# A change to a kernel

A Trainium2 kernel in raw Bass. Each change is traced through the code before it is run; then its result is given, and at the end why.

## The inputs

From the reference program:

~~~python
D_MODEL = 1024
BATCH = 1
SEQ = 512
DEPTH = 2
DEC_BATCH = 8
DEC_SEQ = 4
PAST_LEN = 1024
PAGE_SIZE = 128
R_HEADS = 4
R_DK = 128
R_DV = 256
R_CHUNK = 128
R_QK = R_HEADS * R_DK
R_V = R_HEADS * R_DV
M_HEADS = 8
M_DH = 64
M_W = M_HEADS * M_DH
M_BLOCK = 256
M_TOPK = 3
M_QBLOCK = 128
ROPE_THETA = 10000.0
D_FF = -(-8 * D_MODEL // (3 * 256)) * 256
IN_WIDTH = 2 * R_QK + 2 * R_V + 3 * M_W + 2 * D_MODEL
NORM_EPS = 1e-6
kernel_name = "hybrid_retention_moba_decoder_step"
_drawn_inputs = setup_inputs
def setup_inputs(seed: int = 0) -> dict:
    key = jax.random.key(seed)
    ks = jax.random.split(key, 18)
    f32 = jnp.float32
    n_pages = PAST_LEN // PAGE_SIZE
    n_pool = (DEC_BATCH * n_pages * 5) // 4
    def nrm(k, shape, scale):
        return jax.random.normal(k, shape, f32) * scale
    perm = jax.random.permutation(ks[5], n_pool)[: DEC_BATCH * n_pages]
    return {
        "x_prompt": nrm(ks[0], (BATCH, SEQ, D_MODEL), 1.0),
        "x_sample": nrm(ks[1], (DEC_BATCH, DEC_SEQ, D_MODEL), 1.0),
        "cache_k": nrm(ks[2], (DEPTH, n_pool, PAGE_SIZE, M_HEADS, M_DH), 1.0),
        "cache_v": nrm(ks[3], (DEPTH, n_pool, PAGE_SIZE, M_HEADS, M_DH), 1.0),
        "state_ret": nrm(ks[4], (DEPTH, DEC_BATCH, R_HEADS, R_DK, R_DV), 1.0),
        "page_table": perm.reshape(DEC_BATCH, n_pages).astype(jnp.int32),
        "g_mix": 1.0 + nrm(ks[6], (DEPTH, D_MODEL), 0.02),
        "w_in": nrm(ks[7], (DEPTH, D_MODEL, IN_WIDTH), D_MODEL ** -0.5),
        "w_br_ret": nrm(ks[8], (DEPTH, R_V, D_MODEL), R_V ** -0.5),
        "w_br_att": nrm(ks[9], (DEPTH, M_W, D_MODEL), M_W ** -0.5),
        "w_out": nrm(ks[10], (DEPTH, D_MODEL, D_MODEL), D_MODEL ** -0.5),
        "g_ffn": 1.0 + nrm(ks[11], (DEPTH, D_MODEL), 0.02),
        "w_gu": nrm(ks[12], (DEPTH, D_MODEL, 2 * D_FF), D_MODEL ** -0.5),
        "w_down": nrm(ks[13], (DEPTH, D_FF, D_MODEL), D_FF ** -0.5),
        "g_final": 1.0 + nrm(ks[14], (D_MODEL,), 0.02),
    }
def setup_inputs(seed=0):
    import zlib
    import numpy as np
    out = dict(_drawn_inputs(seed))
    spreads = {}
    factors = {'g_ffn': 2.758, 'g_final': 2.861}
    for name, (base, spread) in spreads.items():
        noise = np.random.default_rng([zlib.crc32(name.encode()), seed]).standard_normal(out[name].shape)
        drawn = base * np.exp(spread * noise) if base else spread * noise
        out[name] = __import__('jax').numpy.asarray(drawn.astype(out[name].dtype))
    for name, factor in factors.items():
        out[name] = (out[name] * factor).astype(out[name].dtype)
    return out
~~~

## The kernel

This version passes the check below. Parts that the changes do not touch are left out, as marked.

~~~python
from contextlib import ExitStack, contextmanager
import numpy as np
import concourse.bass as bass
from concourse import mybir
F32 = mybir.dt.float32
F32R = mybir.dt.float32r
I32 = mybir.dt.int32
ALU = mybir.AluOpType
ACT = mybir.ActivationFunctionType
AX = mybir.AxisListType.X
P = 128
D_MODEL, SEQ, DEPTH = 1024, 512, 2
# ... lines 13 to 17 left out
NS = DEC_B * DEC_L
N = SEQ + NS
HALF = N // 2
KT = D_MODEL // P
FT = D_FF // P
TT = SEQ // P + 1
# ... lines 24 to 29 left out
UC = 256
# ... lines 31 to 42 left out
NF = FT - NQ
# ... lines 44 to 56 left out
U0, T0, _u, _t = {}, {}, 0, 1
for _n, _a, _b in PHASES:
    U0[_n], T0[_n] = _u, _t
    _u, _t = _u + _a, _t + _b
NU, NT = _u, _t - 1
NX = 4 * KT + NF
X0 = {"rg": KT, "br_ret": 2 * KT, "out": 3 * KT, "fin": 4 * KT, "dn": 4 * KT + NF}
S0N = {"br_att": 0, "rg": KT, "br_ret": 2 * KT, "gu": 3 * KT}
# ... lines 65 to 71 stand in the diff
            ("sinm", TT * 32), ("causal", P), ("kdec", 4), ("kdecs", 1), ("own", NG * NS), ("headm", 8),
            ("sel", 16), ("seqm", 8), ("qds", 128), ("decs", NS), ("rank", 4)]
# ... lines 74 to 118 left out
        self.eng, self.sem, self.base, self.n = eng, sem, 0, 0
# ... lines 120 to 144 left out
def build(nc, x_prompt, x_sample, cache_k, cache_v, state_ret, page_table, g_mix, w_in, w_br_ret, w_br_att,
# ... lines 146 to 149 left out
    def at(name, shape, dt=F32, off=None):
        size = 4 * int(np.prod(shape[1:]))
        if off is None:
            off, top[0] = top[0], top[0] + (size + 31) // 32 * 32
        assert off + size <= 229344, (name, off + size)
        return nc.alloc_sbuf_tensor_at(name, shape, dt, offset=off)
    def sem(name):
        return ctx.enter_context(nc.semaphore(name))
# ... lines 158 to 160 left out
    MVP, KSO, RKP, RVP = XT[:, 0, 0:SEQ], XT[0:NS, 1, 0:SEQ], XT[:, 2, 0:SEQ], XT[:, 3:5, 0:SEQ]
    XTD = nc.dram_tensor("x_kept", [P, KT, N], F32)
    XHOFF = top[0]
    XH, XL = at("XH", [P, KT, N], F32R), at("XL", [P, KT, N], F32R)
    RAW = at("RAW", [P, 2, 8 * UC])
    WHOFF = top[0]
    WH, WL = at("WH", [P, 2, 8 * UC], F32R), at("WL", [P, 2, 8 * UC], F32R)
# ... lines 168 to 170 left out
    GT = at("GT", [P, 40])
    TOP_RSTDB = top[0]
    RSTDB = at("RSTDB", [P, N])
    EAOFF = top[0]
    assert EAOFF == TOP_RSTDB + 4 * N
    EA = at("EA", [P, 2, N])
    EB = at("EB", [P, 2, N])
    SM = at("SM", [P, 96])
    RT, RTK, VAR = SM[:, 0:5], SM[:, 5:10], SM[:, 10:15]
    NM, RSUM, RINV = SM[:, 20:24], SM[:, 36:40], SM[:, 92:96]
# ... lines 181 to 206 left out
    CH = at("CH", [P, 16, 512], F32R, WHOFF)
# ... lines 208 to 216 left out
    GREG = R1 + 32 * N
    RK = at("RK", [P, TT - 1, 512], F32, GREG)
# ... lines 219 to 221 left out
    RQ = at("RQ", [P, TT, 512], F32, GREG + TT * 6144)
    ROT = at("ROT", [P, KT, N], F32, GREG + TT * 6144)
    MH, ML = at("MH", [P, KT, N], F32R, GREG + TT * 6144), at("ML", [P, KT, N], F32R, GREG)
    ROREG = GREG + TT * 6144 + 4 * KT * N
    RTT = at("RTT", [P, KT, N], F32, ROREG)
    ROH, ROL = at("ROH", [P, KT, N], F32R, ROREG), at("ROL", [P, KT, N], F32R, R1)
    QUADS = 4 * HK * HALF
    XR, SL = at("XR", [P, KT, N], F32, GREG + 8 * N), at("SL", [P, KT, N], F32R, GREG + 8 * N)
# ... lines 230 to 236 stand in the diff
    S0 = at("S0", [P, 4, 4, 256], F32, GREG + TT * 2048)
    ST = at("ST", [P, 4, 256], F32, ROREG + 4 * KT * N)
    SGATE = at("SGATE", [P, KT, NS], F32, ROREG + 4 * KT * N + 4096)
    MT = at("MT", [P, 8, SEQ], F32, GREG)
    QK = at("QK", [P, TT, 1024], F32, GREG + 20480)
    PR = at("PR", [P, 3, 2, 512], F32, GREG + 20480)
# ... lines 243 to 258 left out
    PS = ctx.enter_context(nc.psum_tensor("PS", [P, 8, 512], F32))
# ... lines 260 to 269 left out
    landed = [sem("landed0"), sem("landed1")]
    hi_ready, lo_ready = sem("hi_ready"), sem("lo_ready")
    tile_done, tile_free = sem("tile_done"), sem("tile_free")
# ... lines 273 to 290 left out
        sem(s) for s in ("stk_ready", "xs_kept", "xn_ready", "own_done", "own_act", "rs_done", "rvs_ready"))
    kd_ready, in_done, in_masked, o_done, st_done, st_ready = (
        sem(s) for s in ("kd_ready", "in_done", "in_masked", "o_done", "st_done", "st_ready"))
    ssq_ready, var_ready, rms_ready, o_scaled, ot_done, ot_act, ot_dve = (
        sem(s) for s in ("ssq_ready", "var_ready", "rms_ready", "o_scaled", "ot_done", "ot_act", "ot_dve"))
    s0_in = [sem(f"s0_in{i}") for i in range(4)]
    sn_out = [sem(f"sn_out{i}") for i in range(4)]
    qm_ready, km_ready, ss_done, sn_ready, so_done = (sem(s) for s in ("qm_ready", "km_ready", "ss_done", "sn_ready", "so_done"))
    hi_rot, rot_gated = sem("hi_rot"), sem("rot_gated")
    xt_kept, xt_back = sem("xt_kept"), [sem(f"xt_back{i}") for i in range(4)]
    sig_done, val_ready, hi_val = sem("sig_done"), sem("val_ready"), sem("hi_val")
# ... lines 302 to 304 left out
    landed_up = [sem("landed_up0"), sem("landed_up1")]
    ha_ready, la_ready, h12_ready, l12_ready = (sem(s) for s in ("ha_ready", "la_ready", "h12_ready", "l12_ready"))
# ... lines 307 to 313 stand in the diff
    block = ctx.enter_context(nc.Block())
    def w_chunks(j):
        return {"12": 0, "11": 1, "21": 2, "22": 3} if j else {"12": 0, "21": 1, "22": 2, "11": 3}
    def raw_chunks(j):
        return RAW[:, j, :].rearrange("p (q c) -> p q c", q=4)
    def raw_t12(j):
        return raw_chunks(j)[:, 1:4:2] if j else raw_chunks(j)[:, 2:4]
    def raw_t34(j):
        return raw_chunks(j)[:, 0:3:2] if j else raw_chunks(j)[:, 0:2]
    def a_part(s, low):
        if s == 0:
            return EARLY0[low][:]
        if s == 2:
            return EARLY2[:, 3 * low:3 * low + 3]
        first = 0 if s == 1 else 2 * (s % 2)
        return CH[:, 8 * low + first:8 * low + first + 3]
    def t12(s, low):
# ... lines 331 to 342 stand in the diff
        return V0N["gu"] + (f if f < NC else NC + STEP_OF[f])
    def x_quad(src, r, c):
        return src[:, r * HK:(r + 1) * HK, c * HALF:(c + 1) * HALF]
# ... lines 346 to 354 left out
        slot, before = (r - V_STEP) % 3, (r - V_STEP) // 3
# ... lines 356 to 378 left out
    def pages(eng, lay, seqs, arrived, between=None):
# ... lines 380 to 396 left out
    def _(sp):
# ... lines 398 to 401 left out
        for lay in range(DEPTH):
            def unit(u, slot, parts):
                hold(sp, lo_ready, lay * NU + u + 1)
                if isinstance(u, int) and 2 <= u < U0["br_att"] + 2:
                    hold(sp, tile_done, lay * NT + T0["mqk"] + (u - 2) * TT + {2: ORDERS["mqk"].index(TT - 1), U0["rqk"] + 2: ORDERS["rqk"].index(TT - 1)}.get(u, 0) + 1)
                for dst, src in parts:
                    sp.dma_start(dst, src).then_inc(landed[slot], 16)
            def rows(w, k0, k):
                return w[bass.ds(lay, 1), k0 * P:(k0 + k) * P, :].rearrange("o (k p) c -> p (o k) c", p=P)
            def full(u, slot, w, k, col):
                dst = RAW[:, slot, 0:k * UC].rearrange("p (k c) -> p k c", c=UC)
                h = k // 2
                unit(u, slot, [(dst[:, 0:h], rows(w, 0, h)[:, :, bass.ds(col, UC)]),
                               (dst[:, h:k], rows(w, h, h)[:, :, bass.ds(col, UC)])])
# ... lines 416 to 422 left out
            sp.dma_start(XTD.ap()[:, :, SEQ:N], XN).then_inc(xs_kept, 16)
            hold(sp, tile_done, lay * NT + T0["mqk"] + 1)
            sp.dma_start(CL[:], consts_layer).then_inc(cl_in, 16)
            for j in range(2):
                full(U0["mqk"] + 2 + j, j, w_in, KT, C_MQ + (2 + j) * UC)
                if j == 0:
                    sp.dma_start(XTD.ap()[:, :, 0:SEQ], XT[:, :, 0:SEQ]).then_inc(xt_kept, 16)
# ... lines 430 to 433 left out
            def next_unit(r):
                for at_r, name, j, col in ((2, "rqk", 2, C_RQ), (6, "rqk", 3, C_RQ), (11, "rv", 0, C_RV),
                                           (14, "rv", 1, C_RV), (20, "rv", 2, C_RV), (23, "rv", 3, C_RV),
                                           (27, "br_att", 0, C_GA)):
                    if r == at_r:
                        full(U0[name] + j, j % 2, w_in, KT, col + j * UC)
            sp.wait_ge(ptab_in, 16)
            pages(sp, lay, (0, 1), page_in, next_unit)
            full(U0["br_att"] + 1, 1, w_br_att, 4, 0)
            for i in range(1, 4):
# ... lines 444 to 464 stand in the diff
                src = rows(w_gu, 0, KT)
                unit(U0["gp"] + f, f % 2, [(dst[:, :, 0:P], src[:, :, f * P:(f + 1) * P]),
                                           (dst[:, :, P:UC], src[:, :, D_FF + f * P:D_FF + (f + 1) * P])])
            for s, (kind, f, i) in enumerate(STEPS):
                j = s % 2
                dst, at_c = raw_chunks(j), w_chunks(j)
# ... lines 471 to 479 left out
                for name in ("21", "12"):
                    d, c = quad(name)
                    sp.dma_start(d, c).then_inc(landed_up[j], 16)
            for i in range(4):
                dst = RAW[:, i % 2, 0:NF * UC].rearrange("p (k c) -> p k c", c=UC)
                src = rows(w_down, NQ, NF)[:, :, i * UC:(i + 1) * UC]
                unit(U0["dn"] + i, i % 2, [(dst[:, 0:NF // 2], src[:, 0:NF // 2]), (dst[:, NF // 2:], src[:, NF // 2:])])
        sp.wait_ge(lo_ready, DEPTH * NU + 1)
        for h in range(2):
            sp.dma_start(RAW[:, 0, h * 4 * UC:(h + 1) * 4 * UC].rearrange("p (k c) -> p k c", c=UC),
                         w_in[0, h * 4 * P:(h + 1) * 4 * P, 0:UC].rearrange("(k p) c -> p k c", p=P))\
                .then_inc(landed[0], 16)
        for t in range(TT):
            sp.wait_ge(y_act, t + 1)
            sp.wait_ge(y_dve, t + 1)
            n = ROWS[t]
            dst = y_prompt[0, t * P:(t + 1) * P, :] if t < TT - 1 else y_sample.rearrange("b l d -> (b l) d")
            sp.dma_start(dst, YO[0:n, t, :]).then_inc(y_out, 16)
        sp.wait_ge(y_out, 16 * TT)
    @block.gpsimd
    def _(pool):
        pool.memset(MHALF, -0.5).then_inc(mhalf_set, 1)
        pool.wait_ge(mhalf_set, 1)
        pool.memset(SM[:, 89:90], 0.0).then_inc(tile_done, 1)
# ... lines 504 to 510 left out
        for lay in range(DEPTH):
# ... lines 512 to 522 left out
            pages(pool, lay, (2, 3), page_in_b)
# ... lines 524 to 529 stand in the diff
                    load_state(3)
# ... lines 531 to 533 left out
                    for b in range(DEC_B):
                        hold(pool, sn_ready, lay * 8 + b + 1)
                        pool.dma_start(state_sample[bass.ds(lay, 1), b].rearrange("o h k v -> k (o h) v"),
                                       S0[:, b % 4]).then_inc(sn_out[b % 4], 16)
# ... lines 538 to 554 stand in the diff
                    hold(pool, xt_back[k - 4], lay * 32 + 16)
                pool.dma_start(XT[:, k, :], XTD.ap()[:, k, :]).then_inc(xt_back[k % 4], 16)
# ... lines 557 to 572 left out
    def _(pe):
# ... lines 574 to 595 left out
        for m in range(KT):
# ... lines 597 to 604 left out
            for t, n in enumerate(ROWS):
                bank = (2 * m + (t == TT - 1)) % 8
                dst = PS[:, bank, t * P:(t + 1) * P] if t < TT - 1 else PS[:, bank, 0:NS]
                last = pe.transpose(dst, XIN[0:n, t, m * P:(m + 1) * P], IDENT[0:n, 0:n])
            last.then_inc(xt_done, 1)
        x, kk = (XH, XL), list(range(KT))
        for lay in range(DEPTH):
            def split_ready(u):
                pe.wait_ge(lo_ready, lay * NU + u + 1 + 2)
# ... lines 614 to 689 left out
            def feature_tile(tile, pair, slot, cols, c0, kts, rhs, first=True, final=True, part=None,
                             depth=4):
                wh = WH[:, slot, 0:len(kts) * cols].rearrange("p (k c) -> p k c", c=cols)
                wl = WL[:, slot, 0:len(kts) * cols].rearrange("p (k c) -> p k c", c=cols)
                hi, lo = rhs
                if first:
                    pe.wait_ge(tile_free, lay * NT + tile + 3 - depth)
                for i, k in enumerate(kts):
                    if part is not None and k not in part:
                        continue
                    for a, w, x in ((0, wh, hi), (1, wh, lo), (2, wl, hi)):
                        for h in range(2):
                            block = x[k] if isinstance(x, list) else x[:, k, :]
                            last = pe.matmul(PS[:, 2 * pair + h, 0:HALF], w[:, i, c0:c0 + P],
                                             block[:, h * HALF:(h + 1) * HALF],
                                             start=first and i == 0 and a == 0,
                                             stop=final and i == len(kts) - 1 and a == 2)
                if final:
                    last.then_inc(tile_done, 1)
                return last
# ... lines 710 to 718 left out
            def unit2(u, slot, tile, kts, rhs):
                split_ready(u)
                feature_tile(tile, 2 * slot, slot, UC, 0, kts, rhs)
                feature_tile(tile + 1, 2 * slot + 1, slot, UC, P, kts, rhs)
# ... lines 723 to 990 left out
            for b in range(DEC_B):
# ... lines 992 to 1006 left out
                last.then_inc(ss_done, 1)
# ... lines 1008 to 1012 left out
            feature_tile(T0["br_ret"], 0, 0, UC, 0, kk, x, depth=1)
# ... lines 1014 to 1018 left out
            feature_tile(T0["br_ret"] + 1, 1, 0, UC, P, kk, x)
            pe.wait_ge(tile_free, lay * NT + T0["br_ret"] + 2)
            pe.wait_ge(ot_act, lay * 5 + 5)
            pe.wait_ge(ot_dve, lay * 5 + 5)
# ... lines 1023 to 1034 stand in the diff
                    if n in (1, 4, 7):
                        r, c = {1: (0, 0), 4: (1, 0), 7: (1, 1)}[n]
                        return x[low][:, r * HK + k, c * HALF:(c + 1) * HALF]
                    i = {2: 1, 3: 2, 5: 3, 6: 4}[n]
                    r, c = {1: (1, 1), 2: (0, 0), 3: (0, 1), 4: (1, 0)}[i]
                    return SL[:, r * HK + k, c * HALF:(c + 1) * HALF] if low else SH[i - 1][:, k, :]
                def product(n, w, bank, start=False):
                    if g == 0 and n in (2, 3, 5, 6):
                        pe.wait_ge(xs_lo, lay * 4 + {2: 1, 3: 2, 5: 3, 6: 4}[n])
                    wh, wl = (v.rearrange("p (k c) -> p k c", c=P) for v in w)
                    for k in range(HK):
                        for m, (a, low) in enumerate(((wh, 0), (wh, 1), (wl, 0))):
                            last = pe.matmul(PS[:, bank, 0:HALF], a[:, k, :], moving(n, k, low),
# ... lines 1048 to 1078 stand in the diff
                else:
                    unit2(U0["out"] + j, j, T0["out"] + 2 * j, kk, (MH, ML))
            with pe.Fori(1, 2) as i:
                for j in range(2):
                    unit2(U0["out"] + 2 * i + j, j, T0["out"] + 4 * i + 2 * j, kk, (MH, ML))
# ... lines 1084 to 1093 left out
            def gate_read(s):
                if s >= 0 and STEPS[s][0] == "g":
                    pe.wait_ge(sig_done, lay * NSIG + S0N["gu"] + STEPS[s][1] + 1)
            def seven(s):
                kind, f, i = STEPS[s]
                j = s % 2
                at_c = w_chunks(j)
                c_bank, a_bank, f_bank = 4 * j, 4 * j + 1, 4 * j + 2
                a_hi, a_lo = a_part(s, 0), a_part(s, 1)
                t1, t2 = (0, 1) if j else (1, 0)
                def a_chunk(name):
                    return a_hi[:, at_c[name] - 1, :], a_lo[:, at_c[name] - 1, :]
                def t_chunk(pair, n):
                    return pair(s, 0)[:, n, :], pair(s, 1)[:, n, :]
# ... lines 1108 to 1111 left out
                def product(n, w, bank, start=False):
                    if s == 0:
                        pe.wait_ge(q_lo, lay * 7 + n)
                    wh, wl = (v.rearrange("p (k c) -> p k c", c=P) for v in w)
                    for k in range(HK):
                        for m, (a, low) in enumerate(((wh, 0), (wh, 1), (wl, 0))):
                            last = pe.matmul(PS[:, bank, 0:HALF], a[:, k, :], moving(n - 1, k, low),
                                             start=start and k == m == 0, stop=k == HK - 1 and m == 2,
                                             skip_group_check=not start)
                    return last
# ... lines 1122 to 1171 left out
    def _(act):
# ... lines 1173 to 1196 left out
        for lay in range(DEPTH):
            def split(u, slot, n, prev):
                act.wait_ge(landed[slot], (lay * NU // 2 + u // 2 + 1) * 32 if isinstance(u, int)
                            else lay * (NU * 16) + u * 16 + (32 - 16 * slot))
                act.wait_ge(*prev)
                act.activation(WH[:, slot, 0:n], RAW[:, slot, 0:n], ACT.Copy).then_inc(hi_ready, 1)
# ... lines 1203 to 1205 left out
            def done(tile):
                act.wait_ge(tile_done, lay * NT + tile + 1)
# ... lines 1208 to 1378 left out
            def sig(tile, dst, src, e):
                act.wait_ge(tile_free, lay * NT + tile + 3)
                act.activation(EB[:, dst, :], EA[:, src, :], ACT.Sigmoid).then_inc(sig_done, 1)
# ... lines 1382 to 1390 left out
            def gate_tile(k):
                sig(k + T0["rg"], k % 2, k % 2, k)
                act.wait_ge(val_ready, lay * NVAL + k + (V0N["rg"] + 1))
                act.activation(ROH[:, k, 0:SEQ], ROT[:, k, 0:SEQ], ACT.Copy).then_inc(hi_val, 1)
# ... lines 1395 to 1402 left out
            act.activation(QM[:, 0, :], PS[:, 5, 0:256], ACT.Copy, scale=RRS[:, 0:1]).then_inc(o_scaled, 1)
            ahead("br_ret", 0, 0, 2)
            act.wait_ge(ot_done, lay * 5 + 5)
            act.activation(ROT[:, 0:8:2, SEQ:N], PS[:, 4, 0:P].rearrange("p (h c) -> p h c", c=NS),
                           ACT.Copy).then_inc(ot_act, 1)
# ... lines 1408 to 1497 stand in the diff
                    for m in range(2):
# ... lines 1499 to 1501 left out
            def silu(f):
                act.wait_ge(tile_free, lay * NT + T0["gp"] + 2 * f + 3)
                act.activation(EB[:, 0, :], EA[:, 0, :], ACT.Silu).then_inc(sig_done, 1)
            def hidden_high(f):
                act.wait_ge(val_ready, lay * NVAL + value_at(f) + 1)
# ... lines 1507 to 1510 left out
                if f % 2 == 0:
                    act.activation(KQ[:, k, 0, 0, :], EA[:, 1, 0:HALF], ACT.Copy).then_inc(hq_hi, 1)
# ... lines 1513 to 1515 left out
            def step_done(s):
                act.wait_ge(tile_done, lay * NT + T0["sv"] + 2 * s + 2)
            def unit_done(f):
                act.wait_ge(tile_done, lay * NT + T0["gp"] + 2 * f + 2)
# ... lines 1520 to 1525 left out
            def a_high(s):
                j = s % 2
                act.wait_ge(landed[j], (lay * NU + U0["sv"] + s) * 16 + (32 - 16 * j))
# ... lines 1529 to 1592 left out
            for k in range(KT):
                xg = act.activation(XF[:, k, :], XT[:, k, :], ACT.Copy,
                                    scale=GT[:, bass.ds(8 * lay + (k + 16), 1)])
# ... lines 1596 to 1631 left out
        for t, n in enumerate(ROWS):
            act.wait_ge(tr_done, DEPTH * 16 + t + 1)
            act.activation(YO[0:n, t, 0:512], PS[0:n, out_pair(t), :], ACT.Copy,
                           scale=RT[0:n, t:t + 1]).then_inc(y_act, 1)
    @block.vector
    def _(dve):
        own = Order(dve, dve_own)
        pair = [PS[:, 2 * p:2 * p + 2, 0:HALF] for p in range(4)]
        def halves(a):
            return a.rearrange("p (h c) -> p h c", h=2)
        RB = halves(RSTDB[:])
# ... lines 1643 to 1685 left out
        for lay in range(DEPTH):
            own.base, own.n = lay * LAYER_MARKS + start, 0
            def split(u, slot, n):
                dve.wait_ge(hi_ready, lay * NU + u + 1)
                dve.tensor_tensor(WL[:, slot, 0:n], RAW[:, slot, 0:n], WH[:, slot, 0:n].bitcast(F32),
                                  ALU.subtract).then_inc(lo_ready, 1)
# ... lines 1692 to 1899 left out
            def done(tile):
                dve.wait_ge(tile_done, lay * NT + tile + 1)
# ... lines 1902 to 1950 left out
            def gated(k):
# ... lines 1952 to 1956 left out
                dve.tensor_tensor(ROT[:, k, 0:SEQ], EA[:, m, 0:SEQ], ROT[:, k, 0:SEQ], ALU.mult).then_inc(val_ready, 1)
# ... lines 1958 to 1961 left out
            for b in range(DEC_B):
                gate_scaled(b)
                dve.wait_ge(ss_done, lay * 8 + b + 1)
# ... lines 1965 to 1987 left out
            dve.tensor_tensor(ROL[:, :, SEQ:N], ROT[:, :, SEQ:N], ROH[:, :, SEQ:N].bitcast(F32), ALU.subtract)\
                .then_inc(x_lo, KT)
# ... lines 1990 to 1995 stand in the diff
            def x_low(n, r, c):
                dve.wait_ge(xs_hi, lay * 4 + n)
                dve.tensor_tensor(x_quad(SL, r, c), x_quad(XR, r, c), SH[n - 1][:].bitcast(F32), ALU.subtract)\
# ... lines 1999 to 2088 stand in the diff
                    dve.wait_ge(*back)
                x = XT[:, bass.ds(k, 1), :]
                v = x.rearrange("p o (h c) -> p (o h) c", h=2)
                old = v if back is not None else halves(XP[:, k, :])
                dve.tensor_tensor(v, old, pair[p], ALU.add).then_inc(tile_free, 1)
# ... lines 2094 to 2104 left out
            def valued(f):
                dve.wait_ge(val_ready, lay * NVAL + value_at(f) + 1)
# ... lines 2107 to 2165 left out
            def w_sums(s):
                r, c = raw_chunks(s % 2), w_chunks(s % 2)
                n = lay * (4 * NSU) + 4 * s
                b11, b12, b21, b22 = (r[:, c[q], :] for q in ("11", "12", "21", "22"))
# ... lines 2170 to 2336 left out
~~~

## The check

Each version is built for the chip and then run in the instruction-level simulator with its race detector on. The run must end, and the outputs must be finite and agree with the reference within bounds. A version can fail by a data race, a semaphore race, a deadlock, NaN or inf, wrong values, a read of memory that it has not written, or a refusal by the build. The simulator fills memory that was never written with NaN and refuses most reads of bytes that still belong to an earlier tile.

## Change 1, to the kernel above

~~~diff
--- before.py
+++ after.py
@@ -65,7 +65,8 @@
 V0N = {"rg": 0, "br_ret": KT, "gu": 2 * KT}
 NSIG, NVAL = 3 * KT + FT, 2 * KT + NC + NSU
 NPAIR = NQ // 2
-NGR = 3
+NPL = 1
+NGR = 4 - NPL
 HK = KT // 2
 C_MQ, C_MV, C_RQ, C_RV, C_RG, C_GR, C_GA = 3072, 4096, 0, 1024, 2048, 4608, 5632
 CA_PARTS = [("dect", 4 * P), ("qdt", 4 * P), ("cosr", TT * 64), ("sinr", TT * 64), ("cosm", TT * 32),
@@ -230,7 +231,7 @@
     SH = [at(f"SH{n}", [P, HK, HALF], F32R, o) for n, o in
           enumerate((GREG + 40 * N, GREG + 40 * N + QUADS, R0, R0 + QUADS), 1)]
     assert 40 * N + 2 * QUADS <= TT * 6144 and 2 * QUADS <= 4 * NCA
-    SG = at("SG", [P, KT, N], F32, GREG + TT * 6144)
+    UP = at("UP", [P, N], F32, GREG + TT * 6144 + 4 * N * (KT - 1))
     T12G = at("T12G", [P, 2, 512], F32R, ROREG + 4 * KT * N)
     QM = at("QM", [P, 4, 256], F32, GREG)
     KM = at("KM", [P, DEC_B, P], F32, GREG + 4096)
@@ -307,7 +308,7 @@
     w_sum, prod, copied = sem("w_sum"), sem("prod"), sem("copied")
     xr_in, xr_scaled = [sem(f"xr_in{i}") for i in range(4)], sem("xr_scaled")
     xs_sum, xs_hi, xs_lo = sem("xs_sum"), sem("xs_hi"), sem("xs_lo")
-    landed_gr = [sem("landed_gr0"), sem("landed_gr1")]
+    landed_gr = sem("landed_gr")
     gr_ha, gr_la, gr_sum, gr_h12, gr_l12 = (sem(n) for n in ("gr_ha", "gr_la", "gr_sum", "gr_h12", "gr_l12"))
     gr_prod, gr_copied, gr_up = sem("gr_prod"), sem("gr_copied"), sem("gr_up")
     half_hi, half_lo = sem("half_hi"), sem("half_lo")
@@ -331,12 +332,12 @@
         return FIRST12[low][:] if s == 0 else CH[:, 8 * low + 5:8 * low + 7]
     def t34(s, low):
         return FIRST34[low][:] if s == 0 else CH[:, 7:16:8] if low else T34H[:]
-    def gr_a(g, low):
-        return CH[:, 8 * low + 2 * (g % 2):8 * low + 2 * (g % 2) + 3]
-    def gr_t12(g, low):
-        return T12G[:] if not low else CH[:, 13:15] if g else CH[:, 3:12:8]
+    def gr_a(low):
+        return CH[:, 8 * low:8 * low + 3]
+    def gr_t12(low):
+        return CH[:, 3:12:8] if low else T12G[:]
     def gr_t34(low):
-        return CH[:, 7:16:8] if low else CH[:, 5:7]
+        return CH[:, 8 * low + 6:8 * low + 8]
     def value_of(f):
         return VB[:, 0:2, :].rearrange("p a c -> p (a c)") if f % 2 else EA[:, 1, :]
     def value_at(f):
@@ -444,21 +445,21 @@
                 full(U0["br_att"] + 2 * i, 0, w_in, KT, C_GA + i * UC)
                 full(U0["br_att"] + 2 * i + 1, 1, w_br_att, 4, i * UC)
             run("rg", w_in, C_RG, 2)
-            full(U0["br_ret"], 0, w_in, KT, C_GR)
-            full(U0["br_ret"] + 1, 1, w_br_ret, KT, 0)
-            for g in range(NGR):
-                dst, at_c = raw_chunks(g % 2), w_chunks(g % 2)
+            for i in range(4):
+                dst, at_c = raw_chunks(0), w_chunks(0)
                 def gr_quad(name):
                     r, c = int(name[0]) - 1, int(name[1]) - 1
-                    col = C_GR + (g + 1) * UC + c * P
+                    col = C_GR + i * UC + c * P
                     return (dst[:, at_c[name], :].rearrange("p (k c) -> p k c", c=P),
                             rows(w_in, r * HK, HK)[:, :, col:col + P])
-                unit(U0["br_ret"] + 2 + g, g % 2, [gr_quad("11"), gr_quad("22")])
-                for name in ("21", "12"):
-                    d, c = gr_quad(name)
-                    sp.dma_start(d, c).then_inc(landed_gr[g % 2], 16)
-            for i in range(1, 4):
-                full(U0["br_ret"] + 4 + i, i % 2, w_br_ret, KT, i * UC)
+                if i < NPL:
+                    full(U0["br_ret"] + 2 * i, 0, w_in, KT, C_GR + i * UC)
+                else:
+                    unit(U0["br_ret"] + 2 * i, 0, [gr_quad("11"), gr_quad("22")])
+                    for name in ("21", "12"):
+                        d, c = gr_quad(name)
+                        sp.dma_start(d, c).then_inc(landed_gr, 16)
+                full(U0["br_ret"] + 2 * i + 1, 1, w_br_ret, KT, i * UC)
             run("out", w_out, 0, 2)
             for f in range(NC):
                 dst = RAW[:, f % 2, :].rearrange("p (k c) -> p k c", c=UC)
@@ -524,6 +525,10 @@
             def load_state(b):
                 pool.dma_start(S0[:, b % 4], state_ret[bass.ds(lay, 1), b].rearrange("o h k v -> k (o h) v"))\
                     .then_inc(s0_in[b % 4], 16)
+            def load_x(i):
+                if i:
+                    pool.wait_ge(sn_out[i - 1], lay * 32 + 32)
+                pool.dma_start(XR[:, 2 * i:2 * i + 2, :], XTD.ap()[:, 2 * i:2 * i + 2, :]).then_inc(xr_in[i], 16)
             for c in range(TT):
                 if c == TT - 1:
                     hold(pool, ot_done, lay * 5 + 4)
@@ -538,17 +543,17 @@
                         if 1 <= b < 5:
                             hold(pool, sn_out[b - 1], lay * 32 + 16)
                             load_state(b + 3)
+                    pool.wait_ge(ss_done, lay * 8 + 8)
+                    load_x(0)
+                    load_x(1)
                 hold(pool, var_ready, lay * 5 + c + 1)
                 w = 4 if c < TT - 1 else 1
                 pool.tensor_tensor(RRS[:, 0:w], RMS[:, 0:w], MHALF[:, 0:w], ALU.pow).then_inc(rms_ready, 1)
                 if 1 <= c < TT - 1:
                     hold(pool, ot_done, lay * 5 + c)
                     load_state(c - 1)
-            pool.wait_ge(ss_done, lay * 8 + 8)
-            for i in range(4):
-                if i:
-                    pool.wait_ge(sn_out[i - 1], lay * 32 + 32)
-                pool.dma_start(XR[:, 2 * i:2 * i + 2, :], XTD.ap()[:, 2 * i:2 * i + 2, :]).then_inc(xr_in[i], 16)
+            load_x(2)
+            load_x(3)
             for k in range(KT):
                 hold(pool, x_lo, lay * NX + X0["br_ret"] + k + 1)
                 if k >= 4:
@@ -1023,12 +1028,11 @@
             pe.wait_ge(x_lo, lay * NX + X0["rg"] + KT)
             unit2(U0["br_ret"] + 1, 1, T0["br_ret"] + 2, kk, (ROH, ROL))
             def gr_seven(g):
-                tile, j = T0["br_ret"] + 4 + 2 * g, g % 2
-                at_c = w_chunks(j)
-                c_bank, a_bank, f_bank = 4 * j, 4 * j + 1, 4 * j + 2
-                t1, t2 = (0, 1) if j else (1, 0)
+                u, tile = U0["br_ret"] + 2 * (NPL + g), T0["br_ret"] + 4 * (NPL + g)
+                at_c = w_chunks(0)
+                c_bank, a_bank, f_bank = 0, 1, 2
                 def a_chunk(name):
-                    return [gr_a(g, low)[:, at_c[name] - 1, :] for low in range(2)]
+                    return [gr_a(low)[:, at_c[name] - 1, :] for low in range(2)]
                 def t_chunk(pair, n):
                     return [t[:, n, :] for t in pair]
                 def moving(n, k, low):
@@ -1048,31 +1052,36 @@
                                              start=start and k == m == 0, stop=k == HK - 1 and m == 2,
                                              skip_group_check=not start)
                     return last
-                pair12, pair34 = [gr_t12(g, low) for low in range(2)], [gr_t34(low) for low in range(2)]
+                pair12, pair34 = [gr_t12(low) for low in range(2)], [gr_t34(low) for low in range(2)]
                 pe.wait_ge(gr_la, lay * NGR + g + 1)
                 pe.wait_ge(tile_free, lay * NT + tile)
                 product(1, a_chunk("11"), a_bank, start=True).then_inc(gr_prod, 1)
                 pe.wait_ge(gr_l12, lay * NGR + g + 1)
-                product(2, t_chunk(pair12, t1), f_bank, start=True).then_inc(gr_prod, 1)
+                product(2, t_chunk(pair12, 1), f_bank, start=True).then_inc(gr_prod, 1)
                 pe.wait_ge(gr_copied, lay * (4 * NGR) + 4 * g + 1)
-                product(3, t_chunk(pair12, t2), a_bank).then_inc(gr_prod, 1)
+                product(3, t_chunk(pair12, 0), a_bank).then_inc(gr_prod, 1)
                 product(4, a_chunk("21"), c_bank).then_inc(gr_prod, 1)
-                split_ready(U0["br_ret"] + 2 + g)
+                split_ready(u)
                 pe.wait_ge(gr_copied, lay * (4 * NGR) + 4 * g + 3)
                 product(5, t_chunk(pair34, 0), a_bank).then_inc(gr_prod, 1)
                 product(6, a_chunk("22"), f_bank).then_inc(gr_prod, 1)
                 pe.wait_ge(gr_copied, lay * (4 * NGR) + 4 * g + 4)
                 product(7, t_chunk(pair34, 1), a_bank).then_inc(tile_done, 2)
-            for g in range(NGR):
-                gr_seven(g)
-            pe.wait_ge(half_lo, lay + 1)
-            for m in range(2):
-                feature_tile(T0["br_ret"] + 10 + m, 2 + m, 1, UC, m * P, kk, (ROH, ROL), final=False, part=kk[:4])
-            split_ready(U0["br_ret"] + 5)
-            for m in range(2):
-                feature_tile(T0["br_ret"] + 10 + m, 2 + m, 1, UC, m * P, kk, (ROH, ROL), first=False, part=kk[4:])
-            for i in range(2):
-                unit2(U0["br_ret"] + 6 + i, i, T0["br_ret"] + 12 + 2 * i, kk, (ROH, ROL))
+            def br_halves(i):
+                u, tile = U0["br_ret"] + 2 * i + 1, T0["br_ret"] + 4 * i + 2
+                pe.wait_ge(half_lo, lay * NGR + i - NPL + 1)
+                for m in range(2):
+                    feature_tile(tile + m, 2 + m, 1, UC, m * P, kk, (ROH, ROL), final=False, part=kk[:4])
+                split_ready(u)
+                for m in range(2):
+                    feature_tile(tile + m, 2 + m, 1, UC, m * P, kk, (ROH, ROL), first=False, part=kk[4:])
+            for i in range(1, 4):
+                if i < NPL:
+                    unit2(U0["br_ret"] + 2 * i, 0, T0["br_ret"] + 4 * i, kk, x)
+                    unit2(U0["br_ret"] + 2 * i + 1, 1, T0["br_ret"] + 4 * i + 2, kk, (ROH, ROL))
+                else:
+                    gr_seven(i - NPL)
+                    br_halves(i)
             for j in range(2):
                 if j == 0:
                     unit2_late(U0["out"], 0, T0["out"], (MH, ML), lay * NX + X0["br_ret"] + KT)
@@ -1408,90 +1417,90 @@
             act.wait_ge(rot_gated, lay + 1)
             act.activation(ROH[:, :, SEQ:N], ROT[:, :, SEQ:N], ACT.Copy).then_inc(hi_rot, 1)
             act.wait_ge(st_out, lay * 16 + 16)
+            def x_scale(k):
+                act.wait_ge(xr_in[k // 2], lay * 16 + 16)
+                ins = act.activation(XR[:, k, :], XR[:, k, :], ACT.Copy, scale=GT[:, 8 * lay + k:8 * lay + k + 1])
+                if k == 4:
+                    ins.then_inc(xr_scaled, 1)
+            def s_high(n):
+                r, c = {1: (1, 1), 2: (0, 0), 3: (0, 1), 4: (1, 0)}[n]
+                if n == 1:
+                    act.wait_ge(sn_out[2], lay * 32 + 32)
+                    act.wait_ge(sn_out[3], lay * 32 + 32)
+                act.wait_ge(xs_sum, lay * 4 + (1, 3, 2, 4)[n - 1])
+                act.activation(SH[n - 1][:], x_quad(XR, r, c), ACT.Copy).then_inc(xs_hi, 1)
             def gr_a_high(g):
-                j = g % 2
-                act.wait_ge(landed[j], (lay * NU + U0["br_ret"] + 2 + g) * 16 + (32 - 16 * j))
-                act.wait_ge(landed_gr[j], lay * (64, 32)[j] + (g // 2 + 1) * 32)
+                act.wait_ge(landed[0], (lay * NU // 2 + (U0["br_ret"] + 2 * (NPL + g)) // 2 + 1) * 32)
+                act.wait_ge(landed_gr, (lay * NGR + g + 1) * 32)
                 if g == 0:
-                    act.wait_ge(tile_done, lay * NT + T0["br_ret"] + 2)
+                    act.wait_ge(tile_done, lay * NT + T0["br_ret"] + 4 * NPL - 2)
                 else:
-                    act.wait_ge(gr_prod, lay * (6 * NGR) + 6 * (g - 1) + (3, 1)[g - 1])
-                act.activation(gr_a(g, 0), raw_chunks(j)[:, 1:4], ACT.Copy).then_inc(gr_ha, 1)
+                    act.wait_ge(gr_prod, lay * (6 * NGR) + 6 * g)
+                act.activation(gr_a(0), raw_chunks(0)[:, 1:4], ACT.Copy).then_inc(gr_ha, 1)
             def gr_t12_high(g):
                 act.wait_ge(gr_sum, lay * (4 * NGR) + 4 * g + 3)
-                if g:
-                    act.wait_ge(gr_prod, lay * (6 * NGR) + 6 * (g - 1) + 3)
-                act.activation(gr_t12(g, 0), raw_t12(g % 2), ACT.Copy).then_inc(gr_h12, 1)
-            def gr_step_done(g):
-                act.wait_ge(tile_done, lay * NT + T0["br_ret"] + 6 + 2 * g)
+                act.activation(gr_t12(0), raw_t12(0), ACT.Copy).then_inc(gr_h12, 1)
             def gr_t34_high(g):
                 act.wait_ge(gr_sum, lay * (4 * NGR) + 4 * g + 4)
-                gr_step_done(g - 1)
-                act.activation(gr_t34(0), raw_t34(g % 2), ACT.Copy).then_inc(hi_ready, 1)
+                act.wait_ge(tile_done, lay * NT + T0["br_ret"] + 4 * (NPL + g))
+                act.activation(gr_t34(0), raw_t34(0), ACT.Copy).then_inc(hi_ready, 1)
             def gr_copy(g, dst, src, n):
                 act.wait_ge(gr_prod, lay * (6 * NGR) + 6 * g + n)
                 act.activation(dst, PS[:, src, 0:HALF], ACT.Copy).then_inc(gr_copied, 1)
-            def gr_sig(k):
-                g = k // 2 - 1
-                if k % 2 == 0:
-                    act.wait_ge(tile_free, lay * NT + T0["br_ret"] + 8 + 2 * g)
+            def gr_sig(g, m):
+                if m == 0:
+                    act.wait_ge(tile_free, lay * NT + T0["br_ret"] + 4 * (NPL + g) + 4)
                 else:
                     act.wait_ge(gr_up, lay * (2 * NGR) + 2 * g + 2)
-                act.activation(SG[:, k, :], EA[:, k % 2, :], ACT.Sigmoid).then_inc(sig_done, 1)
+                act.activation(EB[:, m, :], EA[:, m, :], ACT.Sigmoid).then_inc(sig_done, 1)
             def merged_high(k):
                 act.wait_ge(val_ready, lay * NVAL + k + (V0N["br_ret"] + 1))
                 act.activation(MH[:, k, :], G1[:, k, :], ACT.Copy).then_inc(hi_val, 1)
-            def half_high(part):
+            def half_high(i, part):
                 c = slice(part * 4 * UC, (part + 1) * 4 * UC)
+                if part == 0:
+                    act.wait_ge(landed[1], (lay * NU // 2 + (U0["br_ret"] + 2 * i + 1) // 2 + 1) * 32)
+                act.wait_ge(tile_done, lay * NT + T0["br_ret"] + 4 * i + 2 * part)
                 act.activation(WH[:, 1, c], RAW[:, 1, c], ACT.Copy).then_inc((half_hi, hi_ready)[part], 1)
+            for k in (0, 1):
+                x_scale(k)
             sig(T0["br_ret"], 0, 0, 0)
-            for i in range(4):
-                act.wait_ge(xr_in[i], lay * 16 + 16)
-                for k in (2 * i, 2 * i + 1):
-                    scale = act.activation(XR[:, k, :], XR[:, k, :], ACT.Copy, scale=GT[:, 8 * lay + k:8 * lay + k + 1])
-            scale.then_inc(xr_scaled, 1)
+            for k in (2, 3, 4):
+                x_scale(k)
             gr_a_high(0)
-            act.wait_ge(sn_out[2], lay * 32 + 32)
-            act.wait_ge(sn_out[3], lay * 32 + 32)
-            for n, (r, c) in enumerate(((1, 1), (0, 0), (0, 1), (1, 0)), 1):
-                act.wait_ge(xs_sum, lay * 4 + (1, 3, 2, 4)[n - 1])
-                act.activation(SH[n - 1][:], x_quad(XR, r, c), ACT.Copy).then_inc(xs_hi, 1)
-                if n == 2:
-                    gr_t12_high(0)
+            s_high(1)
             sig(T0["br_ret"] + 1, 1, 1, 0)
+            gr_t12_high(0)
+            s_high(2)
+            s_high(3)
             act.wait_ge(x_lo, lay * NX + X0["rg"] + KT)
             for g in range(NGR):
-                b = 4 * (g % 2)
-                gr_t34_high(g)
-                gr_copy(g, PS[:, b, 0:HALF], b + 1, 1)
-                if g == 1:
-                    gr_a_high(2)
-                gr_copy(g, PS[:, b + 3, 0:HALF], b + 2, 2)
+                i = NPL + g
+                if g:
+                    gr_t34_high(g)
+                gr_copy(g, PS[:, 0, 0:HALF], 1, 1)
+                gr_copy(g, PS[:, 3, 0:HALF], 2, 2)
                 if g == 0:
-                    act.wait_ge(tile_free, lay * NT + T0["br_ret"] + 6)
-                else:
+                    gr_t34_high(g)
+                if g:
                     act.wait_ge(gr_up, lay * (2 * NGR) + 2 * g - 1)
-                gr_copy(g, EB[:, 1, 0:HALF], b + 1, 3)
+                gr_copy(g, UP[:, 0:HALF], 1, 3)
                 if g == 0:
-                    gr_a_high(1)
-                for k in (2 * g, 2 * g + 1):
-                    if g == 0:
-                        merged_high(k)
-                    else:
-                        gr_sig(k)
-                gr_copy(g, EB[:, 1, HALF:N], b + 1, 5)
+                    s_high(4)
+                half_high(i, 0)
+                gr_copy(g, UP[:, HALF:N], 1, 5)
+                if g < NGR - 1:
+                    gr_a_high(g + 1)
+                half_high(i, 1)
+                for m in range(2):
+                    merged_high(2 * (i - 1) + m)
+                for m in range(2):
+                    gr_sig(g, m)
                 if g < NGR - 1:
                     gr_t12_high(g + 1)
-            act.wait_ge(landed[1], (lay * NU // 2 + (U0["br_ret"] + 5) // 2 + 1) * 32)
-            half_high(0)
-            gr_step_done(NGR - 1)
-            half_high(1)
-            gr_sig(6)
-            gr_sig(7)
-            for i in range(1, 4):
-                split(U0["br_ret"] + 5 + i, (i + 1) % 2, 8 * UC, (tile_done, lay * NT + T0["br_ret"] + 8 + 2 * i))
-                merged_high(2 * i)
-                merged_high(2 * i + 1)
+            split(U0["br_ret"] + 8, 0, 8 * UC, (tile_done, lay * NT + T0["br_ret"] + 14))
+            merged_high(6)
+            merged_high(7)
             with act.Fori(0, 2) as i:
                 for j in range(2):
                     ahead("out", i, j, 2)
@@ -1990,6 +1999,11 @@
             for b in range(4):
                 dve.wait_ge(sn_out[b], lay * 32 + 32)
             dve.wait_ge(x_lo, lay * NX + X0["rg"] + KT)
+            def x_scale(k):
+                dve.wait_ge(xr_in[k // 2], lay * 16 + 16)
+                ins = dve.tensor_scalar(XR[:, k, :], XR[:, k, :], GT[:, 8 * lay + k:8 * lay + k + 1], None, ALU.mult)
+                if k == KT - 1:
+                    ins.then_inc(xr_scaled, 1)
             def x_sum(n, dst, a, b, op):
                 dve.wait_ge(xs_sum, lay * 4 + n - 1)
                 dve.tensor_tensor(x_quad(XR, *dst), x_quad(XR, *a), x_quad(XR, *b), op).then_inc(xs_sum, 1)
@@ -1999,90 +2013,104 @@
                     .then_inc(xs_lo, 1)
             def gr_a_low(g):
                 dve.wait_ge(gr_ha, lay * NGR + g + 1)
-                dve.tensor_tensor(gr_a(g, 1), raw_chunks(g % 2)[:, 1:4], gr_a(g, 0).bitcast(F32), ALU.subtract)\
+                dve.tensor_tensor(gr_a(1), raw_chunks(0)[:, 1:4], gr_a(0).bitcast(F32), ALU.subtract)\
                     .then_inc(gr_la, 1)
+            def gr_quads():
+                c = w_chunks(0)
+                return [raw_chunks(0)[:, c[q], :] for q in ("11", "12", "21", "22")]
             def gr_sums(g):
-                r, c = raw_chunks(g % 2), w_chunks(g % 2)
                 n = lay * (4 * NGR) + 4 * g
-                b11, b12, b21, b22 = (r[:, c[q], :] for q in ("11", "12", "21", "22"))
+                b11, b12, b21, b22 = gr_quads()
                 dve.wait_ge(gr_la, lay * NGR + g + 1)
                 dve.tensor_tensor(b11, b11, b12, ALU.subtract).then_inc(gr_sum, 1)
                 dve.wait_ge(gr_sum, n + 1)
                 dve.tensor_tensor(b12, b22, b12, ALU.subtract).then_inc(gr_sum, 1)
                 dve.wait_ge(gr_sum, n + 2)
                 dve.tensor_tensor(b22, b22, b11, ALU.add).then_inc(gr_sum, 1)
-                dve.wait_ge(gr_sum, n + 3)
+            def gr_sum4(g):
+                b11, b12, b21, b22 = gr_quads()
+                dve.wait_ge(gr_sum, lay * (4 * NGR) + 4 * g + 3)
                 dve.tensor_tensor(b21, b21, b22, ALU.subtract).then_inc(gr_sum, 1)
             def gr_t12_low(g):
                 dve.wait_ge(gr_h12, lay * NGR + g + 1)
-                dve.tensor_tensor(gr_t12(g, 1), raw_t12(g % 2), gr_t12(g, 0).bitcast(F32), ALU.subtract).then_inc(gr_l12, 1)
+                dve.tensor_tensor(gr_t12(1), raw_t12(0), gr_t12(0).bitcast(F32), ALU.subtract).then_inc(gr_l12, 1)
             def gr_t34_low(g):
-                dve.wait_ge(hi_ready, lay * NU + U0["br_ret"] + 3 + g)
-                dve.tensor_tensor(gr_t34(1), raw_t34(g % 2), gr_t34(0).bitcast(F32), ALU.subtract).then_inc(lo_ready, 1)
+                dve.wait_ge(hi_ready, lay * NU + U0["br_ret"] + 2 * (NPL + g) + 1)
+                dve.tensor_tensor(gr_t34(1), raw_t34(0), gr_t34(0).bitcast(F32), ALU.subtract).then_inc(lo_ready, 1)
             def gr_second(g):
-                done(T0["br_ret"] + 5 + 2 * g)
+                done(T0["br_ret"] + 4 * (NPL + g) + 1)
                 dve.wait_ge(gr_copied, lay * (4 * NGR) + 4 * g + 4)
-                dve.wait_ge(sig_done, lay * NSIG + 2 * g + (S0N["br_ret"] + 2))
-                dve.tensor_tensor(halves(EA[:, 1, :]), halves(EB[:, 1, :]), pair[2 * (g % 2) + 1], ALU.subtract)\
-                    .then_inc(gr_up, 1)
+                dve.tensor_tensor(halves(EA[:, 1, :]), halves(UP), pair[1], ALU.subtract).then_inc(gr_up, 1)
             def gr_first(g):
-                dve.tensor_tensor(halves(EA[:, 0, :]), pair[2 * (g % 2)], RB, ALU.mult).then_inc(tile_free, 2)
+                dve.tensor_tensor(halves(EA[:, 0, :]), pair[0], RB, ALU.mult).then_inc(tile_free, 2)
                 dve.wait_ge(gr_up, lay * (2 * NGR) + 2 * g + 1)
                 dve.tensor_tensor(EA[:, 1, :], EA[:, 1, :], RSTDB[:], ALU.mult).then_inc(gr_up, 1)
-            def merged(i, m, tile, p, gate):
+            def merged(i, m):
+                tile = T0["br_ret"] + 4 * i + 2 + m
+                dve.wait_ge(sig_done, lay * NSIG + S0N["br_ret"] + 2 * i + m + 1)
+                done(tile)
+                dve.tensor_tensor(halves(EA[:, m, :]), pair[2 + m], halves(EB[:, m, :]), ALU.mult).then_inc(tile_free, 1)
+            def added(i, m):
                 k = 2 * i + m
-                dve.wait_ge(sig_done, lay * NSIG + (S0N["br_ret"] + k + 1 if i == 0 else S0N["br_ret"] + KT))
-                done(tile)
-                dve.tensor_tensor(halves(EA[:, m, :]), pair[p], halves(gate), ALU.mult).then_inc(tile_free, 1)
-                dve.wait_ge(tile_free, lay * NT + tile + 3)
+                dve.wait_ge(tile_free, lay * NT + T0["br_ret"] + 4 * i + 5 + m)
                 dve.tensor_tensor(G1[:, k, :], G1[:, k, :], EA[:, m, :], ALU.add).then_inc(val_ready, 1)
             def merged_low(k):
                 dve.wait_ge(hi_val, lay * NX + X0["br_ret"] + k + 1)
                 dve.tensor_tensor(ML[:, k, :], G1[:, k, :], MH[:, k, :].bitcast(F32), ALU.subtract).then_inc(x_lo, 1)
-            def half_low(part):
+            def half_low(i, part):
                 c = slice(part * 4 * UC, (part + 1) * 4 * UC)
-                dve.wait_ge((half_hi, hi_ready)[part], lay * NU + U0["br_ret"] + 6 if part else lay + 1)
+                if part == 0:
+                    dve.wait_ge(half_hi, lay * NGR + i - NPL + 1)
+                else:
+                    dve.wait_ge(hi_ready, lay * NU + U0["br_ret"] + 2 * i + 2)
                 dve.tensor_tensor(WL[:, 1, c], RAW[:, 1, c], WH[:, 1, c].bitcast(F32), ALU.subtract)\
                     .then_inc((half_lo, lo_ready)[part], 1)
             for m in range(2):
                 scaled(T0["br_ret"] + m, m, EA[:, m, :])
-            dve.wait_ge(xr_scaled, lay + 1)
+            for k in (5, 6, 7):
+                x_scale(k)
+            dve.wait_ge(xr_scaled, lay * 2 + 2)
             x_sum(1, (1, 1), (0, 1), (1, 1), ALU.add)
+            gr_a_low(0)
+            gr_sums(0)
             x_sum(2, (0, 1), (0, 0), (0, 1), ALU.subtract)
             x_sum(3, (0, 0), (1, 1), (0, 0), ALU.subtract)
+            x_low(1, 1, 1)
+            gr_t12_low(0)
+            x_low(2, 0, 0)
+            gr_sum4(0)
             x_sum(4, (1, 0), (0, 0), (1, 0), ALU.subtract)
-            gr_a_low(0)
-            gr_sums(0)
-            x_low(1, 1, 1)
-            x_low(2, 0, 0)
-            gr_t12_low(0)
             x_low(3, 0, 1)
+            gr_t34_low(0)
             x_low(4, 1, 0)
+            for g in range(NGR):
+                i = NPL + g
+                if g:
+                    for m in range(2):
+                        merged(i - 1, m)
+                    gr_t34_low(g)
+                    half_low(i, 0)
+                else:
+                    half_low(i, 0)
+                    for m in range(2):
+                        merged(i - 1, m)
+                for m in range(2):
+                    added(i - 1, m)
+                half_low(i, 1)
+                gr_second(g)
+                gr_first(g)
+                if g < NGR - 1:
+                    gr_a_low(g + 1)
+                    gr_sums(g + 1)
+                    gr_t12_low(g + 1)
+                    gr_sum4(g + 1)
+            for k in range(2 * (NPL - 1), 6):
+                merged_low(k)
+            split(U0["br_ret"] + 8, 0, 8 * UC)
             for m in range(2):
-                merged(0, m, T0["br_ret"] + 2 + m, 2 + m, EB[:, m, :])
-            gr_t34_low(0)
-            merged_low(0)
-            merged_low(1)
-            gr_a_low(1)
-            gr_sums(1)
-            gr_t12_low(1)
-            for g in range(NGR - 1):
-                gr_second(g)
-                gr_t34_low(g + 1)
-                gr_first(g)
-                if g + 2 < NGR:
-                    gr_a_low(g + 2)
-                    gr_sums(g + 2)
-                    gr_t12_low(g + 2)
-            half_low(0)
-            gr_second(NGR - 1)
-            half_low(1)
-            gr_first(NGR - 1)
-            for i in range(1, 4):
-                split(U0["br_ret"] + 5 + i, (i + 1) % 2, 8 * UC)
-                for m in range(2):
-                    merged(i, m, T0["br_ret"] + 8 + 2 * i + m, 2 * (i % 2) + m, SG[:, 2 * i + m, :])
-                    merged_low(2 * i + m)
+                merged(3, m)
+                added(3, m)
+                merged_low(6 + m)
             def residual(tile, p, k, gcol, hi, squared, back=None):
                 done(tile)
                 if back is not None:
~~~

### Trace

1. The diff in order.
 - Constants: `NPL = 1`, `NGR = 4 - NPL = 3`.
 - `SG` goes; `UP` arrives at `GREG + TT*6144 + 28*N`.
 - `landed_gr` becomes one semaphore. `gr_a`, `gr_t12` and `gr_t34` get fixed chunks of `CH`.
 - sp: the br_ret units alternate, even in slot 0 and odd in slot 1.
 - gpsimd: `load_x(0)` and `load_x(1)` move ahead of the last `rms_ready`.
 - PE: `gr_seven` uses banks 0 to 2 only, followed by `br_halves`.
 - ACT: `x_scale`, `s_high` and `half_high` are reordered, and `gr_sig` writes `EB`.
 - DVE: it scales k = 5 to 7, and `x_sum`, `x_low`, `gr_sum4`, `merged` and `added` are reordered.

2. Unit counts. Old units were 0, 1, 2 to 4 and 5 to 7; new ones are 2i and 2i+1 for i = 0 to 3. Both give 8 units and 16 tiles. A gr unit adds 32 to `landed[0]` and 32 to `landed_gr`. The waits ask for `(lay*NU//2 + u//2 + 1)*32` and `(lay*NGR+g+1)*32`: 32, 64, 96 in layer 0, 192 at the end of layer 1. The next load into slot 0 is held on `lo_ready` of unit u-2, so the counts close.

3. Chunks of `CH`. Slot 1 of `WH` is chunks 4 to 7, and slot 1 of `WL` is 12 to 15. `gr_a` holds 0:3 and 8:11, `gr_t12(1)` holds 3 and 11, `gr_t34` holds 6:8 and 14:16.
 - Does `half_high(i, 1)` overwrite chunks 6 and 7 while products 5 and 7 read them? It waits `tile_done >= T0+4i+2`, which product 7's `then_inc(tile_done, 2)` reaches.
 - Part 0 waits `T0+4i`, the end of the previous odd unit.
 - `gr_a_high(g+1)` waits for `gr_prod` at 6(g+1), past product 6, the last reader of an A chunk.

4. `UP` is row k = 7 of `ROT` and `MH` (offset 28*N of 32*N). ACT waits `x_lo >= lay*NX+X0["rg"]+KT` before the g loop, so the low split of `ROT` is over. `merged_high(7)` waits on a `val_ready` that DVE raises after `gr_second(2)` has read `UP`.

5. `load_x` against the state, with N = 544, in bytes from GREG: XR pair i starts at 4352 + 4352i. `KM` ends at 8192; S0 slot 0 is 10240 to 14336, slot 1 to 18432, slot 2 to 22528. Pair 0 meets KM, covered by `ss_done` 8. Pair 1 meets slot 0, covered by `sn_out[0]` at 32. Pairs 2 and 3 also wait `sn_out[1]` and `sn_out[2]`. The PE reads of the state for `so_done` are among the lines left out. The stores waited on were all issued in the loop above, so these new waits add no visible cycle.

6. The split scaling. ACT scales k = 0 to 4 and adds 1 at k = 4; DVE scales 5 to 7 and adds 1 at k = 7. The wait is `lay*2+2`, so `x_sum(1)` sees all eight rows scaled.

7. The DVE order around the x sums. Does any `x_low` overwrite something that a later `x_sum` needs? `XR` and `SL` are both `at(..., [P, KT, N], ..., GREG + 8*N)`, so `x_quad(SL, r, c)` and `x_quad(XR, r, c)` are the same bytes. The new sequence is:
 - `x_sum(1, (1,1), (0,1), (1,1))`
 - `x_sum(2, (0,1), (0,0), (0,1))`
 - `x_sum(3, (0,0), (1,1), (0,0))`
 - `x_low(1, 1, 1)`: writes quad (1,1), which no later sum reads
 - `x_low(2, 0, 0)`: writes quad (0,0)
 - `gr_sum4(0)`
 - `x_sum(4, (1, 0), (0, 0), (1, 0), ALU.subtract)`: reads quad (0,0)
 Before the change all four sums preceded the first `x_low`. Now `x_low(2)` replaces the third sum in (0,0) by its residue against `SH[1]`, and sum 4 then reads that residue.

8. Is that write at least ordered before the read? `x_low(2)` increments `xs_lo`. `gr_sum4(0)` waits `gr_sum >= 3`, reached by an instruction issued before `x_low(2)`. `x_sum(4)` waits `xs_sum >= 3`, reached by `x_sum(3)`, also earlier. No printed DVE wait names `xs_lo`. PE waits for `xs_lo` at products 2, 3, 5 and 6, yet nothing from PE comes back to DVE between the two instructions. The Trainium skill's VectorE page says the DRAIN does not make a same-engine read-after-write safe, and that AWS's compiler also treats it as needing a semaphore. The rest of this DVE code follows that: each `x_sum` waits for its predecessor's count, and `gr_first` waits `gr_up`. The pair is a write and a read of the same 4*272 elements per partition with no completion wait between them. The one instruction between, `gr_sum4(0)`, touches RAW only.

9. Values if the pair happens to run in order: (1,0) becomes residue minus x(1,0) in place of sum 3 minus x(1,0). `SH[3]` and the fourth low quad carry it into product 6 for all three gr steps. The numbers stay finite but are wrong by the size of a full activation, so this place fails either way.

10. Cycles through the remaining order, g = 0. PE product 5 needs `xs_lo` 3, which follows `s_high(3)`, before the g loop. Product 6 needs `xs_lo` 4, which follows `s_high(4)`, after the copy of product 3. DVE reaches `x_low(4)` after `gr_t34_low(0)`, whose `hi_ready` ACT raises before `s_high(4)`. No cycle shows. Middle trip, g = 1: `gr_sig(1, 0)` waits `tile_free` at T0+12, two tiles past `merged(1, 1)`, so `EB` is free. Last trip, g = 2: `ML` is written only after `gr_second(2)` has seen product 7, so SL is free.

11. Weighing. Counts, chunk reuse and `UP` close. The fault is `x_low(2, 0, 0)` ahead of `x_sum(4, ...)` on aliased bytes, certain on every schedule. With the race detector on, the unordered read after write in layer 0 should be met before any output is compared; wrong values are the second candidate should the detector take DVE order as enough.

Verdict before the run: it fails with a data race (chance of passing: 3 in 100).

### Result

The version failed with a data race.

~~~text
RaceCondition: Single-core race (core 0)
READ(XR_109) without proper synchronization with prior op WRITE(SL_110) which is DVE instruction #585, but this READ is only synchronized with DVE instructions through #582.
Prior Instruction I-26234 : DVE TensorTensor wait:S[xs_hi]>=2 out=[dt.float32r@SL_110_set:[[4352, 128], [544, 4], [1, 272]]] in=[dt.float32@XR_109_set:[[4352, 128], [544, 4], [1, 272]], dt.float32@SH2_112_set:[[1088, 128], [1, 1088]]] op=AluOpType.subtract  update:S[xs_lo]++1
Current Instruction I-26238 : DVE TensorTensor wait:S[xs_sum]>=3 out=[dt.float32@XR_109_set+2176:[[4352, 128], [544, 4], [1, 272]]] in=[dt.float32@XR_109_set:[[4352, 128], [544, 4], [1, 272]], dt.float32@XR_109_set+2176:[[4352, 128], [544, 4], [1, 272]]] op=AluOpType.subtract  update:S[xs_sum]++1
~~~

## Trying a fix

Step 7 found it, and step 8 the missing wait. The prior write SL_110, DVE #585, is `x_low(2, 0, 0)`; the read of XR_109 is `x_sum(4, ...)`, whose `xs_sum >= 3` reaches only `x_sum(3)`, #582. Sum 4 must read quad (0,0) first, so it moves up.

~~~diff
--- before.py
+++ after.py
@@ -2076,9 +2076,9 @@
             x_sum(2, (0, 1), (0, 0), (0, 1), ALU.subtract)
             x_sum(3, (0, 0), (1, 1), (0, 0), ALU.subtract)
+            x_sum(4, (1, 0), (0, 0), (1, 0), ALU.subtract)
             x_low(1, 1, 1)
             gr_t12_low(0)
             x_low(2, 0, 0)
             gr_sum4(0)
-            x_sum(4, (1, 0), (0, 0), (1, 0), ALU.subtract)
             x_low(3, 0, 1)
             gr_t34_low(0)
~~~

Sum 4 reads sum 3's result behind `xs_sum >= 3`, and every `x_low` follows it. `x_low(2)` then writes after a read on the same queue, as `x_low(1)` did after `x_sum(3)` without complaint. Counts stay at four and sum 4 waits on nothing new from ACT, so no cycle arises. The interleaved gr work stays. The remaining risk is a hidden fault in the later trips or in layer 1; the recount of chunks, `UP` and tiles shows none. Chance of passing: 83 in 100.

The patched version failed with a data race.

~~~text
RaceCondition: Single-core race (core 0)
WRITE(EA_60) without proper synchronization with prior op READ(EA_60) which is DVE instruction #595, but this WRITE is only synchronized with DVE instructions through #593.
Prior Instruction I-26256 : DVE TensorTensor wait:S[tile_free]>=101 out=[dt.float32@G1_50_set+544:[[4352, 128], [1, 544]]] in=[dt.float32@G1_50_set+544:[[4352, 128], [1, 544]], dt.float32@EA_60_set+544:[[1088, 128], [1, 544]]] op=AluOpType.add  update:S[val_ready]++1
Current Instruction I-26261 : DVE TensorTensor wait:S[gr_copied]>=4 out=[dt.float32@EA_60_set+544:[[1088, 128], [1, 544]]] in=[dt.float32@UP_115_set:[[544, 128], [1, 544]], dt.float32@PS_set+1024:[[4096, 128], [512, 2], [1, 272]]] op=AluOpType.subtract  update:S[gr_up]++1
~~~

### A second try, on top of the first

The first fault is gone; the race it hid now shows, and the forecast's tolerance for a write after a read on one engine was wrong. The prior read, #595, is `added(0, 1)` reading `EA[:, 1, :]` and raising `val_ready`. The write is `gr_second(0)`. DVE is synchronized only through #593, `merged(0, 1)`, by the `tile_free` wait of `added`. Before the change `merged_low(0)` and `merged_low(1)` stood between: their `hi_val` comes from `merged_high`, which waits `val_ready`. The change moved them behind the loop. `gr_second(g)` follows k = 2(NPL+g)-1, so it needs `val_ready` at `V0N["br_ret"] + 2*(NPL+g)`; that also covers `gr_first`'s write to `EA[:, 0, :]`. The same slip: `x_low(1)` and `x_low(2)` overwrite quads read by sums 3 and 4, which their `xs_hi` does not cover. One wait for `xs_sum` 4 mends both.

~~~diff
--- before.py
+++ after.py
@@ -2040,4 +2040,5 @@
             def gr_second(g):
                 done(T0["br_ret"] + 4 * (NPL + g) + 1)
+                dve.wait_ge(val_ready, lay * NVAL + V0N["br_ret"] + 2 * (NPL + g))
                 dve.wait_ge(gr_copied, lay * (4 * NGR) + 4 * g + 4)
                 dve.tensor_tensor(halves(EA[:, 1, :]), halves(UP), pair[1], ALU.subtract).then_inc(gr_up, 1)
@@ -2077,4 +2078,5 @@
             x_sum(3, (0, 0), (1, 1), (0, 0), ALU.subtract)
             x_sum(4, (1, 0), (0, 0), (1, 0), ALU.subtract)
+            dve.wait_ge(xs_sum, lay * 4 + 4)
             x_low(1, 1, 1)
             gr_t12_low(0)
~~~

Both new waits count increments that DVE itself has already issued, so neither can close a cycle, and the next increments of `val_ready` and `xs_sum` follow them in DVE's order. For g = 0, 1, 2 the count is 2, 4, 6 past `V0N["br_ret"]`, the last `added` each time. Other EA writes wait on `sig_done`, which covers `gr_first`. The risk left is a further hidden fault in trips 1 and 2 or in layer 1, through lines not printed. Chance of passing: 76 in 100.

The patched version passed the check.

The run confirms that the patch cures both reported races in the simulator; the patched version was not run on a chip. The `val_ready` wait is the needed order. The `xs_sum` wait adds more than any run required: the first patched version got past both `x_low` writes unreported, so the second cause's "The same slip" is unproven for `x_low(2)`. For `x_low(1)` it does not hold: in the first patched order `x_sum(4)` stands before it and waits `xs_sum >= 3`, which covers sum 3's read. The "tolerance ... was wrong" is shown for `EA` only. Given up is the late place of the fourth sum, behind `x_low(1)`, `gr_t12_low(0)`, `x_low(2)` and `gr_sum4(0)`.

## Why change 1 failed

The rule that decides the first fault is in the message: a DVE read after a DVE write of the same bytes needs a completion wait or an explicit drain. A skill page (VectorE) agrees that the DRAIN after each DVE op does not make such a pair safe. In the passing kernel all four sums came before the first `x_low`. A wait on `xs_lo` alone would have left the residue in the quad, and the values wrong.

The second fault's rule is in its message: the detector also refused a write after a read on one engine, where no wait had covered the read. The `hi_val` waits of `merged_low` had protected it.

A chip would be harmed by the first fault too (not run). The VectorE page measured that one intervening DVE op removes the staleness, and `gr_sum4(0)` intervenes. The sum would then read the residue, and wrong values would reach product 6. No run shows whether the second fault would harm a chip.

The trace in hindsight. Steps 7 and 8 decided the first failure, and they hold. Recounted and holding: `landed_gr` 32, 64, 96 and 192 (step 2 prints these after both formulas, but they belong to `landed_gr` alone); XR pairs of 4352 bytes against S0 slots ending at 14336, 18432 and 22528; `gr_sig(1, 0)` at T0+12. Step 5 left the PE readers of the state on unprinted lines, and no run reported them. Step 1 is wrong on one point, which decided nothing: only the low half of `gr_t12` lies in `CH`, and the high half is `T12G`.

The trace missed the second fault. Step 10 followed the middle trip for `EB` and the last for SL, but did not examine `EA[:, 1, :]`, which `added(i - 1, 1)` reads and `gr_second(g)` then overwrites; the first try's run reported that pair. Step 11's doubt, whether the detector accepts DVE order for the first pair, is settled: it does not. Step 9's wrong values were not run; the patched version lacks their cause, since its fourth sum comes before every `x_low`.

To carry over. When DVE steps are reordered among tensors placed at explicit offsets, compare the byte ranges under every name: an in-place low split must stay behind each sum that still needs the full value, and a count reached by a sum issued before the split does not order a read after the split's write. When a step moves away, ask also which later write its waits had protected.
